# A change to a kernel

A Trainium2 kernel in Tile. Each change is traced through the code before it is run; then its result is given, and at the end why.

## The inputs

From the reference program:

~~~python
D_MODEL = 1024
BATCH = 1
SEQ = 1024
DEPTH = 1
CTX_LEN = 256
GRID_W = 64
RET_HEADS = 4
RET_DK = 128
RET_DV = 128
RET_QK = RET_HEADS * RET_DK
RET_V = RET_HEADS * RET_DV
DIFF_HEADS = 4
DIFF_HD = 64
DIFF_DV = 2 * DIFF_HD
DIFF_QK = DIFF_HEADS * 2 * DIFF_HD
DIFF_V = DIFF_HEADS * DIFF_DV
MIX_WIDTH = RET_V + DIFF_V
IN_COLS = 2 * RET_QK + 2 * RET_V + 2 * DIFF_QK + DIFF_V
D_FF = 2816
CONV_WIDTH = 3
CHUNK = 128
Q_BLOCK = 128
ROPE_BASE = 10000.0
EPS = 1e-6
GN_EPS = 1e-5
N_MOD = 6
kernel_name = "hybrid_retention_diffattn_dit_layer"
_drawn_inputs = setup_inputs
def setup_inputs(seed: int = 0) -> dict:
    key = jax.random.key(seed)
    ks = jax.random.split(key, 20)
    f32 = jnp.float32
    D = D_MODEL
    a = 5.0 + jnp.arange(RET_HEADS, dtype=f32)
    base_logit = jnp.log(2.0 ** a - 1.0)
    return {
        "x": jax.random.normal(ks[0], (BATCH, SEQ, D), f32),
        "c": jax.random.normal(ks[1], (BATCH, D), f32),
        "ctx": jax.random.normal(ks[2], (BATCH, CTX_LEN, D), f32),
        "c_ctx": jax.random.normal(ks[3], (D,), f32),
        "w_mod": jax.random.normal(ks[4], (DEPTH, D, N_MOD * D), f32) * (0.5 * D ** -0.5),
        "b_mod": jax.random.normal(ks[5], (DEPTH, N_MOD * D), f32) * 0.02,
        "norm1_g": 1.0 + 0.02 * jax.random.normal(ks[6], (DEPTH, D), f32),
        "w_in": jax.random.normal(ks[7], (DEPTH, D, IN_COLS), f32) * D ** -0.5,
        "ret_decay_logit": base_logit[None, None, :] + 0.1 * jax.random.normal(ks[8], (DEPTH, 2, RET_HEADS), f32),
        "ret_gn_g": 1.0 + 0.02 * jax.random.normal(ks[9], (DEPTH, 2, RET_V), f32),
        "diff_lambda": 0.1 * jax.random.normal(ks[10], (DEPTH, 4, DIFF_HD), f32),
        "diff_subln_g": 1.0 + 0.02 * jax.random.normal(ks[11], (DEPTH, DIFF_V), f32),
        "w_out": jax.random.normal(ks[12], (DEPTH, MIX_WIDTH, D), f32) * MIX_WIDTH ** -0.5,
        "norm2_g": 1.0 + 0.02 * jax.random.normal(ks[13], (DEPTH, D), f32),
        "w_up": jax.random.normal(ks[14], (DEPTH, D, 2 * D_FF), f32) * D ** -0.5,
        "conv_w": jax.random.normal(ks[15], (DEPTH, CONV_WIDTH, 2 * D_FF), f32) * CONV_WIDTH ** -0.5,
        "conv_b": 0.02 * jax.random.normal(ks[16], (DEPTH, 2 * D_FF), f32),
        "w_down": jax.random.normal(ks[17], (DEPTH, D_FF, D), f32) * D_FF ** -0.5,
        "final_g": 1.0 + 0.02 * jax.random.normal(ks[18], (D,), f32),
    }
def setup_inputs(seed=0):
    import zlib
    import numpy as np
    out = dict(_drawn_inputs(seed))
    spreads = {}
    factors = {'norm1_g': 6.214,
     'ret_gn_g': 8.0,
     'diff_lambda': 5.072,
     'diff_subln_g': 8.0,
     'norm2_g': 8.0,
     'conv_b': 8.0,
     'final_g': 2.903}
    for name, (base, spread) in spreads.items():
        noise = np.random.default_rng([zlib.crc32(name.encode()), seed]).standard_normal(out[name].shape)
        drawn = base * np.exp(spread * noise) if base else spread * noise
        out[name] = __import__('jax').numpy.asarray(drawn.astype(out[name].dtype))
    for name, factor in factors.items():
        out[name] = (out[name] * factor).astype(out[name].dtype)
    return out
~~~

## The kernel

This version passes the check below. Parts that the changes do not touch are left out, as marked.

~~~python
import itertools
from contextlib import ExitStack, nullcontext
import concourse.bass as bass
import concourse.tile as tile
from concourse import mybir
from concourse._compat import with_exitstack
F32 = mybir.dt.float32
F32R = mybir.dt.float32r
BF16 = mybir.dt.bfloat16
AF = mybir.ActivationFunctionType
ALU = mybir.AluOpType
AX = mybir.AxisListType
PSUM = bass.MemoryType.PSUM
DRAM = bass.MemoryType.DRAM
P = 128
D = 1024
KD = D // P
L = 1024
NT = L // P
LC = 256
NTC = LC // P
# ... lines 22 to 32 left out
COL_BMOD = 16
COL_N1 = 64
# ... lines 35 to 38 left out
NCOLS = COL_CB + 44
# ... lines 40 to 75 left out
):
    nc = tc.nc
    mm = nc.tensor.matmul
    kp = ctx.enter_context(tc.tile_pool(name="kp", bufs=1))
    edge = ctx.enter_context(tc.tile_pool(name="edge", bufs=1, side="right"))
    dr = ctx.enter_context(tc.tile_pool(name="dr", bufs=1, space=DRAM))
    cl = kp.tile([P, NCOLS], F32, name="cl")
# ... lines 83 to 104 left out
    def passes(ps, lt, rt, first, last, more=False):
        lh, ll = lt
        rh, rl = rt
        mm(ps, lh, rh, start=first, stop=False, skip_group_check=more)
        mm(ps, lh, rl, start=False, stop=False, skip_group_check=more)
        mm(ps, ll, rh, start=False, stop=last, skip_group_check=more)
# ... lines 111 to 118 left out
    M = NF // 2
    a_d = [[dr.tile([P, 2, 512], F32, name=f"ad{i}_{m}") for m in range(M)] for i in range(3)]
    a_d.append([dr.tile([P, 2, 512], F32, name=f"ad3_{m}") for m in range((M + 1) // 2)])
# ... lines 122 to 126 left out
    with ExitStack() as p1:
        pctx = p1.enter_context(ExitStack())
        first = ExitStack()
        xr = first.enter_context(tc.tile_pool(name="xr", bufs=1, side="right"))
        hp = p1.enter_context(tc.tile_pool(name="hp", bufs=1))
        psx = p1.enter_context(ExitStack())
        pst = psx.enter_context(tc.tile_pool(name="pst1", bufs=3, space=PSUM, side="right"))
        psl = p1.enter_context(ExitStack())
        ps_a = psl.enter_context(tc.tile_pool(name="psa1", bufs=2, space=PSUM))
        psbS = psx.enter_context(ExitStack())
        ps_b = psbS.enter_context(tc.tile_pool(name="psb1", bufs=3, space=PSUM))
        banks = dict(mm=itertools.cycle([ps_b] * 3 + [ps_a] * 2))
        def mm_tile(name):
            return next(banks["mm"]).tile([P, 512], F32, name=name, tag="mm")
        def tr_tile(shape, name):
            return next(banks["tr"]).tile(shape, F32, name=name, tag="tr")
        ev = p1.enter_context(tc.tile_pool(name="ev", bufs=2))
        wp = p1.enter_context(tc.tile_pool(name="wp", bufs=5))
        hT = [[hp.tile([P, KD, 512], F32R, name=f"hT{a}{i}") for i in range(2)] for a in range(2)]
        xs0 = [xr.tile([P, D], F32, name=f"xs{t}") for t in range(4)]
        cT = []
        sm = hp.tile([P, 16], F32, name="sm")
        mcol = hp.tile([P, KD, 2, 2], F32, name="mcol")
        csil = hp.tile([P, KD, 2], F32, name="csil")
        nc.scalar.activation(csil.rearrange("p k t -> p (k t)"), cl[:, COL_C : COL_C + 16], AF.Silu)
        def split_slice(src, pool):
            raw = wr.tile([P, 2, 512], F32, name="raw")
            nc.sync.dma_start(out=raw, in_=src)
            whi = pool.tile([P, 2, 512], F32R, name="whi")
            wlo = pool.tile([P, 2, 512], F32R, name="wlo")
            nc.scalar.copy(whi, raw)
            nc.vector.tensor_tensor(out=wlo, in0=raw, in1=r32(whi), op=ALU.subtract)
            return whi, wlo
        def stream_parts(b):
            sl = []
            def more():
                kk = len(sl)
                sl.append(split_slice(w_in[b][:, 2 * kk : 2 * kk + 2, :], m2p if (b, kk) in ((5, 1), (2, 3)) else wp))
            def get(k, c0, c1):
                return tuple(t[:, k % 2, c0:c1] for t in sl[k // 2])
            return get, more
        def stream_block(b):
            get, more = stream_parts(b)
            for _ in range(KD // 2):
                more()
            return get
        rp = p1.enter_context(tc.tile_pool(name="rp", bufs=1))
        late = p1.enter_context(ExitStack())
        wr = late.enter_context(tc.tile_pool(name="wr", bufs=2))
        def lat_lhs(t, k):
            return tuple(hT[a][t // 4][:, k, (t % 4) * P : (t % 4 + 1) * P] for a in range(2))
        def ctx_lhs(t, k):
            return tuple(cT[a][:, k, t * P : (t + 1) * P] for a in range(2))
# ... lines 180 to 190 left out
        def dv_row(c):
            return dv_d[c * P : (c + 1) * P, :].rearrange("p (h e) -> p h e", h=H)
        class Pair:
            def __init__(self, n):
                self.h, self.g = divmod(n, NT // 2)
                self.qk = rt.tile([P, 2, 2, P], F32, name="qk")
                nc.sync.dma_start(out=self.qk, in_=rqk_d[self.h][:, :, 2 * self.g * P : (2 * self.g + 2) * P].rearrange("p i (s l) -> p i s l", s=2))
            def score(self):
# ... lines 199 to 202 left out
                nc.gpsimd.tensor_tensor(out=self.qq, in0=self.qk[:, 0].unsqueeze(2).to_broadcast(over), in1=qd[:, self.h].unsqueeze(1).to_broadcast(over), op=ALU.mult)
                pc = tr_tile([P, 2, P], "pc2")
                for s in range(2):
                    mm(pc[:, s, :], self.qk[:, 1, s, :], self.qk[:, 0, s, :], start=True, stop=True)
                self.sc = rt.tile(over, F32, name="sc")
                nc.vector.tensor_tensor(out=self.sc, in0=pc.unsqueeze(2).to_broadcast(over), in1=dec[:, self.h].unsqueeze(1).to_broadcast(over), op=ALU.mult)
            def output(self, s):
                if s == 0:
                    self.po = tr_tile([P, 2, 2, P], "po")
                for d in range(2):
                    mm(self.po[:, s, d, :], self.sc[:, s, d, :], self.v[:, s, :], start=True, stop=False)
                    mm(self.po[:, s, d, :], self.qq[:, s, d, :], states_at[self.h][d][:, 2 * self.g + s, :], start=False, stop=True)
            def squares(self):
                self.o = rt.tile([P, 2, 2, P], F32, name="o")
                nc.scalar.copy(self.o, self.po)
# ... lines 218 to 221 left out
                nc.scalar.activation(self.ss, self.ss, AF.Identity, bias=geps)
                nc.gpsimd.tensor_tensor(out=self.ss, in0=self.ss, in1=mhalf[:, :4], op=ALU.pow)
            def gate(self):
                for i in range(4):
                    o = self.o[:, i // 2, i % 2, :]
                    nc.vector.scalar_tensor_tensor(out=o, in0=o, scalar=self.ss[:, i : i + 1], in1=gn[:, i % 2, self.h * P : (self.h + 1) * P], op0=ALU.mult, op1=ALU.mult)
                self.y = rt.tile([P, 2, P], F32, name="y")
                nc.gpsimd.tensor_tensor(out=self.y, in0=self.o[:, :, 0, :], in1=self.o[:, :, 1, :], op=ALU.add)
                last_y[:] = [nc.gpsimd.tensor_tensor(out=self.y, in0=self.y, in1=self.sg, op=ALU.mult)]
            def turn(self):
# ... lines 232 to 235 left out
                nc.scalar.copy(yr[:, 0], pt)
# ... lines 237 to 240 left out
        def states(heads):
# ... lines 242 to 246 left out
            def load_until(n):
                for i in range(len(kvs), min(n, len(seq))):
                    h, d, g, _ = seq[i]
                    kvs.append(kvs[-1] if g == 0 and d == 1 else load_kv(h, g, "kvs", 0))
# ... lines 251 to 256 left out
            yield
            ahead = scaled_keys(0)
            for i, (h, d, g, cs) in enumerate(seq):
                if i % len(one) == 0:
                    states_at[h] = [rt.tile([P, NT, P], F32, name=f"S{e}") for e in range(2)]
# ... lines 262 to 267 left out
                for c in cs:
                    mm(pu[:, c, :], ks[:, c, :], kv[:, 1, c, :], start=True, stop=True)
                for c in cs:
                    made[d] += 1
                    k = made[d] if made[d] >= 0 else NT - 1
                    dst = states_at[h][d][:, NT - 1 - k if d else k, :]
                    if last[d] is None:
                        nc.vector.tensor_copy(dst, pu[:, c, :])
                    else:
                        nc.vector.scalar_tensor_tensor(out=dst, in0=last[d], scalar=cd[:, d * H + h : d * H + h + 1], in1=pu[:, c, :], op0=ALU.mult, op1=ALU.add)
                    last[d] = dst
                yield
        def outputs():
            n_pairs, per_head = H * NT // 2, NT // 2
            pairs, more = {}, states((2, 3))
            for n in range(-2, n_pairs + 2):
# ... lines 284 to 290 left out
                if n == per_head - 1 or forming and n % 2 == 0:
                    next(more)
                yield
                if 0 <= n < n_pairs:
                    pairs[n].output(0)
                yield
                if forming:
                    next(more)
                yield
# ... lines 300 to 302 left out
                yield
                if 0 <= n - 1 < n_pairs:
                    pairs[n - 1].gate()
                if forming:
                    next(more)
                yield
                if 0 <= n - 2 < n_pairs:
                    pairs[n - 2].turn()
                yield
        side = {"g": iter(()), "rate": 0.0, "due": 0.0}
        def tick():
            side["due"] += side["rate"]
            while side["due"] >= 1.0:
                side["due"] -= 1.0
                next(side["g"], None)
        def beside(g, rate, due=0.0):
            for _ in side["g"]:
                pass
            side.update(g=g, rate=rate, due=due)
        def natural(wget, lhs, tiles, finish):
            for t in tiles:
                pt = mm_tile("pn")
                for k in range(KD):
                    passes(pt, lhs(t, k), wget(k, 0, 512), k == 0, k == KD - 1)
                    tick()
                finish(t, pt)
        def store_to(dst, func=AF.Copy, scale=1.0, c0=0, center=False):
            def fin(t, pt):
                st = ev.tile([P, 4, P], F32, name="st")
                nc.scalar.activation(st.rearrange("p h e -> p (h e)"), pt, func, scale=scale)
                if center:
                    mu = ev.tile([P, 32], F32, name="mu")[:, 0:4]
                    nc.vector.tensor_reduce(out=mu, in_=st, axis=AX.X, op=ALU.add)
                    nc.vector.tensor_scalar(out=mu, in0=mu, scalar1=1.0 / P, scalar2=None, op0=ALU.mult)
                    nc.vector.tensor_tensor(out=st, in0=st, in1=mu.unsqueeze(2).to_broadcast([P, 4, P]), op=ALU.subtract)
                nc.sync.dma_start(out=dst(c0 + t), in_=st)
            return fin
        def split_store(src, dst):
            n = src.shape[-1]
            hl = ev.tile([P, 2, 512], F32R, name="xhl")
            nc.scalar.copy(hl[:, 0, :n], src)
            nc.vector.tensor_tensor(out=hl[:, 1, :n], in0=src, in1=r32(hl[:, 0, :n]), op=ALU.subtract)
            nc.sync.dma_start(out=dst.rearrange("p m a l -> (p m) a l"), in_=r32(hl[:, :, :n]))
        def rotated(pt, dst, rtab, blk, scale, col0, h, hf):
# ... lines 347 to 351 left out
            nc.vector.scalar_tensor_tensor(out=xa, in0=pt, scalar=scale, in1=cs, op0=ALU.mult, op1=ALU.mult)
            nc.vector.tensor_tensor(out=xb, in0=xb, in1=sn, op=ALU.mult)
            nc.vector.tensor_tensor(out=xa, in0=xa, in1=xb, op=ALU.add)
            c0 = col0 + hf * 512
            if blk == 32:
                split_store(xa, dst[h][:, :, :, c0 : c0 + 512])
            else:
                nc.sync.dma_start(out=dst[h][:, c0 : c0 + 512], in_=xa)
            return xa
        def natural_copy(xa, h, hf):
            pk = pst.tile([P, 4, P], F32, name="pk", tag="tr")
# ... lines 363 to 365 left out
            nc.scalar.copy(st, pk)
            for i in range(2):
                nc.sync.dma_start(out=kvg_d[1 + 2 * hf + i][:, h, 0], in_=st[:, 2 * i : 2 * i + 2, :])
        def transposed(wget, dst, rtab, blk, scale, col0, order, nat=False):
            todo = None
            for h, hf in order:
                pt = mm_tile("pl")
                for k in range(KD):
                    passes(pt, wget(k, h * P, (h + 1) * P), tuple(hT[a][hf][:, k, :] for a in range(2)), k == 0, k == KD - 1)
                    tick()
                    if todo and k == KD - 2:
                        natural_copy(*todo)
                xa = rotated(pt, dst, rtab, blk, scale, col0, h, hf)
# ... lines 379 to 381 left out
        def modulations2():
            def load(n):
                wt = m2p.tile([P, D], F32, name="wm2", bufs=4)
                tc.keep_in_program_order(nc.sync.dma_start(out=wt, in_=w_mod2[n // KD, n % KD]))
                return wt
            wts, acc, done = [], None, None
            for n in range(4 * KD + 3):
                if n < 4 * KD:
                    wts.append(load(n))
                i, k = divmod(n - 3, KD)
                if k == 0 and n >= 3:
                    done, acc = acc, m2p.tile([P, D], F32, name="macc", bufs=2)
                    nc.gpsimd.memset(acc, 0.0)
                    tc.keep_in_program_order(nc.sync.dma_start(out=acc[0:1, :], in_=rows[:, R_BMOD + (2 + i) * D : R_BMOD + (3 + i) * D]))
                if n >= 3:
                    nc.vector.scalar_tensor_tensor(out=acc, in0=wts.pop(0), scalar=csil[:, k, 0:1], in1=acc, op0=ALU.mult, op1=ALU.add)
                if k == 3 and i > 0:
                    turned_sums(i - 1, done)
                yield
            yield
            yield
            turned_sums(3, acc)
        def turned_sums(i, acc):
            if i in (0, 3):
                dst = g1_d if i == 0 else g2_d
                for n in range(2):
                    pg = pst.tile([P, 512], F32, name="pg", tag="tr")
                    mm(pg, ones, acc[:, n * 512 : (n + 1) * 512], start=True, stop=True)
                    st = ev.tile([P, 512], F32, name="st")
                    nc.scalar.copy(st, pg)
                    nc.sync.dma_start(out=dst[:, n * 512 : (n + 1) * 512], in_=st)
            else:
                pg = pst.tile([P, KD, 2], F32, name="pg2", tag="tr")
                for d in range(KD):
                    mm(pg[:, d, :], acc[:, d * P : (d + 1) * P], ones[:, 0:2], start=True, stop=True)
                if i == 1:
                    nc.vector.tensor_copy(m2[:, 0, :], pg[:, :, 0])
                else:
                    nc.vector.tensor_scalar(out=m2[:, 1, :], in0=pg[:, :, 0], scalar1=1.0, scalar2=None, op0=ALU.add)
                    nc.vector.tensor_tensor(out=m2[:, 1, :], in0=m2[:, 1, :], in1=cl[:, COL_N2 : COL_N2 + KD], op=ALU.mult)
        by_head = [(h, hf) for h in range(H) for hf in range(2)]
        m2c = p1.enter_context(ExitStack())
        with ExitStack() as p0:
            xp = p0.enter_context(tc.tile_pool(name="xp", bufs=1))
            cz = xp.tile([P, KD, 32], F32, name="cz")
            nc.gpsimd.memset(cz, 0.0)
            nc.vector.tensor_copy(cz[:, :, 0:2], csil)
            fold = xp.tile([P, 2], F32, name="fold")
            nc.vector.tensor_tensor(out=fold, in0=ident[:, 0:2], in1=ident[:, 32:34], op=ALU.add)
            for g in (64, 96):
# ... lines 432 to 460 stand in the diff
                rsqrt(sm[:, col : col + 1], sm[:, col : col + 1], 1.0 / D, EPS, 1)
                nc.vector.tensor_scalar(out=xt, in0=xt, scalar1=sm[:, col : col + 1], scalar2=None, op0=ALU.mult)
            def modulate(tiles, d, who, hi, lo):
                n = len(tiles) * P
                pt = pst.tile([P, 512], F32, name="pt", tag="tr")
                for i, t in enumerate(tiles):
                    nc.tensor.transpose(pt[:, i * P : (i + 1) * P], t[:, d * P : (d + 1) * P], ident)
                sh = mcol[:, d, 0, who : who + 1]
                a = mcol[:, d, 1, who : who + 1]
                nc.scalar.activation(hi, pt[:, :n], AF.Identity, scale=a, bias=sh)
                tmp = xp.tile([P, 512], F32, name="tmp", bufs=2)
# ... lines 472 to 545 stand in the diff
        lg = rc.tile([P, 8], F32, name="lg")
        dec = rc.tile([P, H, 2, P], F32, name="dec")
        qd = rc.tile([P, H, 2, P], F32, name="qd")
        kd = rc.tile([P, H, 2], F32, name="kd")
        cd = rc.tile([P, 8], F32, name="cd")
        geps = rc.tile([P, 1], F32, name="geps")
        nc.vector.memset(geps, GN_EPS * P)
# ... lines 553 to 559 stand in the diff
        for h in range(H):
            pt = mm_tile("pc")
            for k in range(KD):
                passes(pt[:, :LC], wg(k, h * P, (h + 1) * P), tuple(cT[a][:, k, :] for a in range(2)), k == 0, k == KD - 1)
            split_store(pt[:, :LC], dk_d[h][:, :, :, 0:LC])
        transposed(wg, dk_d, rtab, 32, 1.0, LC, by_head[1:])
        with tc.tile_pool(name="rc0", bufs=1) as r0:
            lp = r0.tile([P, 4, 64], F32, name="lp")
            nc.sync.dma_start(out=lp.rearrange("p a b -> p (a b)"), in_=rows[0, R_LAM : R_LAM + 256].partition_broadcast(P))
            nc.sync.dma_start(out=lg, in_=rows[0, R_DEC : R_DEC + 8].partition_broadcast(P))
            mk = r0.tile([P, 2, P], F32, name="mk")
            for dst, c0, n in ((dec, K_REL, H * 2 * P), (qd, K_Q, H * 2 * P), (mk, K_M, 2 * P)):
                nc.sync.dma_start(out=dst, in_=consts[:, c0 : c0 + n].rearrange("p (h d l) -> p h d l", d=2, l=P) if dst is not mk else consts[:, c0 : c0 + n].rearrange("p (d l) -> p d l", d=2))
            nc.sync.dma_start(out=kd, in_=consts[:, K_K : K_K + 2 * H].rearrange("p (h d) -> p h d", d=2))
            nc.sync.dma_start(out=gn, in_=rows[0, R_GN : R_GN + 1024].rearrange("(d e) -> d e", d=2).partition_broadcast(P))
            lpm = r0.tile([P, 2, 64], F32, name="lpm")
            nc.vector.tensor_tensor(out=lpm, in0=lp[:, 0:4:2, :], in1=lp[:, 1:4:2, :], op=ALU.mult)
            ls = r0.tile([P, 2], F32, name="ls")
            nc.vector.tensor_reduce(out=ls, in_=lpm, axis=AX.X, op=ALU.add)
            nc.scalar.activation(ls, ls, AF.Exp)
            nc.vector.tensor_scalar(out=nlam, in0=ls[:, 1:2], scalar1=ls[:, 0:1], scalar2=LAMBDA_INIT, op0=ALU.subtract, op1=ALU.subtract)
            nc.vector.tensor_scalar(out=subg, in0=cl[:, COL_SUB : COL_SUB + H], scalar1=(1.0 - LAMBDA_INIT) * SQP, scalar2=None, op0=ALU.mult)
            ez = r0.tile([P, 8], F32, name="ez")
            zz = r0.tile([P, 8], F32, name="zz")
            z2 = r0.tile([P, 8], F32, name="z2")
            acc = r0.tile([P, 8], F32, name="acc")
            nc.vector.tensor_scalar(out=ez, in0=lg, scalar1=-1.0, scalar2=None, op0=ALU.mult)
            nc.vector.tensor_tensor(out=ez, in0=ez, in1=lg, op=ALU.min)
            nc.scalar.activation(ez, ez, AF.Exp)
            nc.vector.tensor_scalar(out=zz, in0=ez, scalar1=2.0, scalar2=None, op0=ALU.add)
            nc.vector.reciprocal(zz, zz)
            nc.vector.tensor_tensor(out=zz, in0=zz, in1=ez, op=ALU.mult)
            nc.vector.tensor_tensor(out=z2, in0=zz, in1=zz, op=ALU.mult)
            nc.vector.memset(acc, 1.0 / 19.0)
            for m in range(17, 0, -2):
                nc.vector.tensor_tensor(out=acc, in0=acc, in1=z2, op=ALU.mult)
                nc.vector.tensor_scalar(out=acc, in0=acc, scalar1=1.0 / m, scalar2=None, op0=ALU.add)
            nc.vector.tensor_tensor(out=acc, in0=acc, in1=zz, op=ALU.mult)
            nc.vector.tensor_scalar(out=lg, in0=lg, scalar1=0.0, scalar2=None, op0=ALU.min)
            nc.vector.scalar_tensor_tensor(out=lg, in0=acc, scalar=-2.0, in1=lg, op0=ALU.mult, op1=ALU.add)
            nc.vector.tensor_scalar(out=gn, in0=gn, scalar1=SQP, scalar2=None, op0=ALU.mult)
            nc.scalar.activation(cd, lg, AF.Exp, scale=float(P))
            for h in range(H):
                for d in range(2):
                    l1 = lg[:, d * H + h : d * H + h + 1]
                    nc.scalar.activation(dec[:, h, d, :], dec[:, h, d, :], AF.Exp, scale=l1)
                    nc.vector.tensor_tensor(out=dec[:, h, d, :], in0=dec[:, h, d, :], in1=mk[:, d, :], op=ALU.mult)
# ... lines 607 to 609 left out
        natural(wg, ctx_lhs, range(NTC), store_to(kvg_row(1), center=True))
        natural(wg, lat_lhs, range(NT), store_to(kvg_row(1), c0=NTC, center=True))
        wg = stream_block(1)
        natural(wg, ctx_lhs, range(NTC), store_to(kvg_row(0), scale=RET_SCALE))
        beside(iter(()), 0.0)
        pctx.close()
        m2c.close()
        rtab = load_rope(0)
        rtx = p1.enter_context(ExitStack())
        rt = rtx.enter_context(tc.tile_pool(name="rt", bufs=2, side="right"))
        transposed(wg, [q[:, 1] for q in rqk_d], rtab, 64, RET_SCALE, 0, by_head, True)
        wg = stream_block(3)
        psbS.close()
# ... lines 623 to 625 left out
        banks.update(mm=itertools.cycle([ps_a, ps_a, mm2]), tr=itertools.cycle([pst] * 3 + [tr2] * 2))
        beside(states((0, 1)), 21 / 62, 0.7)
        natural(wg, lat_lhs, range(NT), store_to(kvg_row(2), func=AF.Silu, c0=NTC))
        wg = stream_block(0)
        beside(outputs(), 1.35, -18.0)
# ... lines 631 to 634 left out
        beside(iter(()), 0.0)
        rtx.close()
        late.close()
        psx.close()
        banks["mm"] = itertools.repeat(ps_a)
        alv, alp, alk, al, alpad, alq = [aload.enter_context(tc.tile_pool(name=f"al{nm}", bufs=2, side="right", reuse_waits="tile")) for nm in ("v", "p", "k", "", "pad", "q")]
        pss = {m: aload.enter_context(tc.tile_pool(name=f"pss{m}", bufs=1, space=PSUM, side="right", reuse_waits="tile")) for m in (1, 0)}
        alpad.tile([P, 1024], F32, name="alpad", bufs=1)
        n_units = NT * H
        units = {}
        class Unit:
            def __init__(self, i):
                self.h, self.qt = divmod(i, NT)
# ... lines 648 to 651 left out
            def scores(self, m):
                self.pa[m] = pss[m].tile([P, 1536], F32, name="pA")
                qs = slice(self.qt % 4 * P, (self.qt % 4 + 1) * P)
                for c0, c1 in ((0, 512), (512, 1024), (1024, LK)):
                    for i in range(2):
                        mm(self.pa[m][:, c0:c1], self.q[:, m, i, qs], self.k[:, m, c0:c1], start=(i == 0), stop=(i == 1))
            def least(self, m):
                nc.vector.tensor_reduce(out=self.mt[:, m : m + 1], in_=self.pa[m][:, :LK], axis=AX.X, op=ALU.min)
            def exp(self, m):
                self.p[m] = alp.tile([P, LK], F32, name=f"p{m}")
                nc.scalar.activation(self.p[m], self.pa[m][:, :LK], AF.Exp, scale=-1.0, bias=self.mt[:, m : m + 1], accum_out=self.s[:, m : m + 1])
            def ratio(self):
                self.r = al.tile([P, 32], F32, name="r")[:, 0:1]
                nc.vector.reciprocal(self.r, self.s[:, 1:2])
                nc.vector.scalar_tensor_tensor(out=self.r, in0=self.r, scalar=self.s[:, 0:1], in1=nlam, op0=ALU.mult, op1=ALU.mult)
            def combine(self):
                nc.vector.scalar_tensor_tensor(out=self.p[0], in0=self.p[1], scalar=self.r, in1=self.p[0], op0=ALU.mult, op1=ALU.add)
# ... lines 669 to 672 left out
            def turned(self, g):
                if self.aT is None:
                    self.aT = at.tile([P, NKT, P], F32, name="aT")
                n = min(4, NKT - 4 * g)
                nc.scalar.copy(self.aT[:, 4 * g : 4 * g + n, :], self.pt[g][:, :n, :])
            def values(self, g):
                if g == 0:
                    self.pv = psa.tile([P, P], F32, name="pv", tag="s", bufs=2)
                for c in range(4 * g, min(4 * g + 4, NKT)):
                    mm(self.pv, self.aT[:, c, :], self.v[:, c, :], start=(c == 0), stop=(c == NKT - 1))
            def out(self):
                self.o = at.tile([P, P], F32, name="oa")
                nc.scalar.copy(self.o, self.pv)
            def square(self):
# ... lines 687 to 690 left out
                nc.gpsimd.tensor_tensor(out=self.e, in0=self.s[:, 0:1], in1=self.s[:, 0:1], op=ALU.mult)
            def rstd(self):
                nc.vector.scalar_tensor_tensor(out=self.ss, in0=self.e, scalar=EPS * P, in1=self.ss, op0=ALU.mult, op1=ALU.add)
# ... lines 694 to 702 left out
            def low(self):
                nc.vector.scalar_tensor_tensor(out=self.lo, in0=self.py, scalar=self.gain, in1=r32(self.hi), op0=ALU.mult, op1=ALU.subtract)
# ... lines 705 to 708 left out
        def load(i):
            h, qt = divmod(i, NT)
# ... lines 711 to 729 left out
        for i in range(3):
            with tc.issue_after(last_y[0].ins):
                fore.append(load(i))
# ... lines 733 to 738 left out
        psl.close()
# ... lines 740 to 743 left out
    yT = [[p.tile([P, KD, 512], F32R, name=f"yT{a}{i}") for i, p in enumerate((ypa, ypb))] for a in range(2)]
    ctx_wo = ctx.enter_context(ExitStack())
    wo = ctx_wo.enter_context(tc.tile_pool(name="wo", bufs=1))
    g1 = wo.tile([P, D], F32, name="g1")
    def out_weights(n, sl, eng=nc.sync, low=nc.vector, lag=0):
        raws = []
        for k in range(KD + lag):
            if k < KD:
                raw = wo.tile([P, 512], F32, name="woraw", bufs=4)
                eng.dma_start(out=raw, in_=w_out[n][:, k, :])
                raws.append(raw)
            yield
            if k >= lag:
                whi = wo.tile([P, 512], F32R, name="wohi", bufs=9)
                wlo = wo.tile([P, 512], F32R, name="wolo", bufs=9)
                nc.scalar.copy(whi, raws[k - lag])
                low.tensor_tensor(out=wlo, in0=raws[k - lag], in1=r32(whi), op=ALU.subtract)
                sl.append((whi, wlo))
    wo_first = []
    wo_gen = out_weights(0, wo_first, nc.gpsimd, nc.gpsimd, 2)
    with ExitStack() as p2:
        at = p2.enter_context(tc.tile_pool(name="at", bufs=2))
# ... lines 766 to 768 left out
        for n in range(n_units + 8):
# ... lines 770 to 775 left out
            if n in (8, 10, 12, 14):
                a, i = divmod(n // 2 - 4, 2)
# ... lines 778 to 785 left out
            if n + 3 < n_units:
                after = units[n - 5].pool_ins if n >= 5 else last_va[0]
                with tc.issue_after(after.ins):
                    fore.append(load(n + 3))
        in_order(start)
    aload.close()
    ctx_r = ctx.enter_context(ExitStack())
    wst = ctx_r.enter_context(tc.tile_pool(name="wst", bufs=2, side="right"))
    wop = ctx_r.enter_context(tc.tile_pool(name="wop", bufs=6, side="right"))
    psA = ctx_r.enter_context(tc.tile_pool(name="psA", bufs=4, space=PSUM))
    def split_op(src):
        hi = wop.tile([P, 4, P], F32R, name="whi")
        lo = wop.tile([P, 4, P], F32R, name="wlo")
        nc.scalar.copy(hi, src)
        nc.vector.tensor_tensor(out=lo, in0=src, in1=r32(hi), op=ALU.subtract)
        return hi, lo
    def raw_load(name, src, pool=None):
        o = (pool or wst).tile([P, KD, P], F32, name=name)
        nc.sync.dma_start(out=o, in_=src)
        return o
    def product(ps, op, tt, first):
        hi, lo = op
        for k in range(4):
            passes(ps, (hi[:, k, :], lo[:, k, :]), (tt[0][:, k, :], tt[1][:, k, :]), first and k == 0, k == 3, not first)
# ... lines 810 to 812 left out
    x1hp = rawp.enter_context(tc.tile_pool(name="x1h", bufs=1, side="right"))
    rwp = rawp.enter_context(tc.tile_pool(name="rwp", bufs=1, side="right"))
    pstS = ExitStack()
    pst = pstS.enter_context(tc.tile_pool(name="pst3", bufs=2, space=PSUM, side="right"))
    x1lS = ExitStack()
    x1lp = x1lS.enter_context(tc.tile_pool(name="x1l", bufs=1, side="right"))
    xo = x1lS.enter_context(tc.tile_pool(name="xo", bufs=1, side="right"))
    x1 = [(x1lp if t < 4 else x1hp).tile([P, D], F32, name=f"x1_{t}") for t in range(NT)]
    raw0 = rwp.tile([P, KD, 512], F32, name="raw0")
    sm2 = rwp.tile([P, 64], F32, name="sm2")
    for t in range(NT):
        nc.sync.dma_start(out=x1[t], in_=x[t * P : (t + 1) * P, :])
    def norm2(t):
        nc.sync.dma_start(out=x1_d[t], in_=x1[t])
        sq = xo.tile([P, D], BF16, name="sq2")
        nc.scalar.activation(sq, x1[t], AF.Square, accum_out=sm2[:, t : t + 1])
        rsqrt(sm2[:, t : t + 1], sm2[:, t : t + 1], 1.0 / D, EPS, 1)
        nc.vector.tensor_scalar(out=x1[t], in0=x1[t], scalar1=sm2[:, t : t + 1], scalar2=None, op0=ALU.mult)
    def turned(hf, d, raw, on_act):
        pt = pst.tile([P, 512], F32, name="pt3", tag="tr")
# ... lines 833 to 861 left out
    with ExitStack() as p3:
        ps = p3.enter_context(tc.tile_pool(name="ps3", bufs=2, space=PSUM))
        for n in range(2):
# ... lines 865 to 867 left out
            for t in range(NT):
# ... lines 869 to 872 left out
                dst = x1[t][:, n * 512 : (n + 1) * 512]
# ... lines 874 to 920 left out
        return (next(bank_cycle) if pool is None else pool).tile([P, 512], F32, name=name, tag="bank")
# ... lines 922 to 939 left out
    chain, second, first, fifth, third = {}, {}, {}, {}, {}
# ... lines 941 to 959 left out
    beside(iter(()), 0.0)
    tmpS.close()
    rawp.close()
    bank_cycle = itertools.cycle([psC] * 2 + [psB] * 2 + [psA] * 4)
    with ExitStack() as p4:
        up = p4.enter_context(tc.tile_pool(name="up", bufs=2, side="right", reuse_waits="tile"))
        def conv(u, idx):
            w = [cl[:, COL_CW + i * 44 + idx : COL_CW + i * 44 + idx + 1] for i in range(3)]
            t = up.tile([P, L], F32, name="tconv", bufs=4)
            nc.scalar.activation(t, u, AF.Identity, scale=w[1], bias=cl[:, COL_CB + idx : COL_CB + idx + 1])
            nc.vector.scalar_tensor_tensor(out=t[:, 1:], in0=u[:, : L - 1], scalar=w[0], in1=t[:, 1:], op0=ALU.mult, op1=ALU.add)
            nc.vector.scalar_tensor_tensor(out=t[:, : L - 1], in0=u[:, 1:], scalar=w[2], in1=t[:, : L - 1], op0=ALU.mult, op1=ALU.add)
            return t
        third_b = p4.enter_context(tc.tile_pool(name="third_b", bufs=1, side="right", reuse_waits="tile"))
        raws.append(up_load(NSUM))
        held = {}
        def down_operands(j, g):
            m, odd = divmod(j, 2)
# ... lines 978 to 987 left out
            nc.vector.tensor_tensor(out=s21[:, 1, :], in0=held["hi"], in1=hi, op=ALU.add)
# ... lines 989 to 992 left out
        class Block:
# ... lines 994 to 998 left out
            def begin(self):
# ... lines 1000 to 1006 left out
                self.ua = first[j] if j in first else first_sum(self.chain, second[j])
                self.ub = up.tile([P, L], F32, name="ub")
            def middle(self):
                j = self.j
                product(self.chain, self.op("p6"), T2, False)
                nc.scalar.copy(self.ua[:, 512:], self.chain)
                if j < NSUM:
                    self.third, self.fifth = third[j], fifth[j]
                    nc.vector.tensor_tensor(out=self.ua[:, 512:], in0=self.fifth, in1=self.ua[:, 512:], op=ALU.add)
# ... lines 1016 to 1019 left out
                nc.scalar.copy(self.ub[:, 512:], self.chain)
                nc.vector.tensor_tensor(out=self.ub[:, 512:], in0=self.fifth, in1=self.ub[:, 512:], op=ALU.add)
            def end(self):
# ... lines 1023 to 1025 left out
                nc.vector.tensor_tensor(out=self.ua[:, 512:], in0=self.third, in1=self.ua[:, 512:], op=ALU.add)
                nc.scalar.copy(self.ub[:, :512], self.chain)
            def gated(self):
# ... lines 1029 to 1031 left out
                nc.vector.tensor_tensor(out=ta, in0=ta, in1=tb, op=ALU.mult)
                down_operands(self.j, ta)
        last = None
        for j in range(NF):
            if NSUM < j + 1 < NF:
                raws.append(up_load(j + 1))
            blk = Block(j)
            blk.begin()
            if last is not None:
# ... lines 1041 to 1045 left out
        C = 512
# ... lines 1047 to 1051 left out
        def step(pd, a, b, first, last, more=False, ts=range(4)):
            for t in ts:
                passes(pd[t], tuple(g[:, t * P : (t + 1) * P] for g in a), b, first, last, more)
        c1 = [bank(f"c1_{t}", psB if t < 2 else psC) for t in range(4)]
        c2 = [bank(f"c2_{t}", psA) for t in range(4)]
        for m in range(2):
            pa = flat(raw_load("wra", a_d[0][m].rearrange("p c (a b) -> p (c a) b", b=P)))
            pb = wst.tile([P, KD, P], F32, name="wrb")
# ... lines 1060 to 1065 left out
    ctx_t.close()
    ctx_y.close()
    ctx_ya.close()
    with ExitStack() as p5:
        dop = p5.enter_context(tc.tile_pool(name="dop", bufs=2, side="right", reuse_waits="tile"))
        fin = p5.enter_context(tc.tile_pool(name="fin", bufs=1, side="right", reuse_waits="tile"))
        wres = p5.enter_context(tc.tile_pool(name="wres", bufs=1, reuse_waits="tile"))
        slots = itertools.cycle(("wra", "wrb"))
        def a_pair(i, m, n=2, alone=False):
            raw = raw_load(next(slots), a_d[i][m].rearrange("p c (a b) -> p (c a) b", b=P)) if n == 2 else wst.tile([P, KD, P], F32, name=next(slots))
            if n == 1:
                nc.sync.dma_start(out=raw[:, 0:4, :], in_=a_d[i][m][:, 0, :].rearrange("p (a b) -> p a b", b=P))
            raw = flat(raw)[:, : n * C]
            if alone:
                return [split1(raw[:, c * C : (c + 1) * C]) for c in range(n)]
            o = dop.tile([P, 2, 2 * C], F32R, name="ghl")
            nc.scalar.copy(o[:, 0, : n * C], raw)
            nc.vector.tensor_tensor(out=o[:, 1, : n * C], in0=raw, in1=r32(o[:, 0, : n * C]), op=ALU.subtract)
# ... lines 1084 to 1104 left out
        acc = [fin.tile([P, D], F32, name=f"acc{t}") for t in range(NT)]
        g2bc = fin.tile([P, D], F32, name="g2bc")
        nc.sync.dma_start(out=g2bc, in_=g2_d)
        fg = fin.tile([P, D], F32, name="fg")
        nc.sync.dma_start(out=fg, in_=rows[0, R_FG : R_FG + D].partition_broadcast(P))
        sm4 = fin.tile([P, NT, 2], F32, name="sm4")
        halves = [slice(0, C), slice(C, D)]
        def keep(pd, r, c):
            for t in range(4):
                nc.scalar.copy(acc[4 * r + t][:, halves[c]], pd[t])
        def add_to(pd, r, c):
            for t in range(4):
                dst = acc[4 * r + t][:, halves[c]]
                nc.vector.tensor_tensor(out=dst, in0=pd[t], in1=dst, op=ALU.add)
        def residual(t, c, src=None):
            xt = fin.tile([P, C], F32, name="x1t", bufs=4)
            nc.sync.dma_start(out=xt, in_=x1_d[t][:, halves[c]])
            dst = acc[t][:, halves[c]]
            nc.vector.tensor_tensor(out=dst, in0=dst if src is None else src, in1=g2bc[:, halves[c]], op=ALU.mult)
            nc.vector.tensor_tensor(out=dst, in0=dst, in1=xt, op=ALU.add)
            jk = fin.tile([P, C], BF16, name="jk", bufs=2)
            nc.scalar.activation(jk, dst, AF.Square, accum_out=sm4[:, t, c : c + 1])
        def rstd(t):
            nc.vector.tensor_tensor(out=sm4[:, t, 0:1], in0=sm4[:, t, 0:1], in1=sm4[:, t, 1:2], op=ALU.add)
            rsqrt(sm4[:, t, 0:1], sm4[:, t, 0:1], 1.0 / D, EPS, 1)
        def scaled(t, c0, c1_):
            x_ = acc[t][:, c0:c1_]
            nc.vector.scalar_tensor_tensor(out=x_, in0=x_, scalar=sm4[:, t, 0:1], in1=fg[:, c0:c1_], op0=ALU.mult, op1=ALU.mult)
# ... lines 1133 to 1150 left out
        for m in range(M):
# ... lines 1152 to 1156 left out
            nc.scalar.copy(hi, W[m, 1, 0])
            less(lo, W[m, 1, 0], r32(hi))
            T4s.append((hi, lo))
        add_to(c1, 1, 1)
        add_to(c2, 0, 1)
        def rows_before(m):
            if m < 4:
                residual(m, 1)
                rstd(m)
                scaled(m, 0, D)
                residual(4 + m, 1)
                dst = acc[4 + m][:, C:]
                nc.vector.tensor_tensor(out=dst, in0=dst, in1=fg[:, C:], op=ALU.mult)
# ... lines 1170 to 1199 left out
    for kind, hd in ((0, 128), (1, 64)):
        nf = hd // 4
        inv = np.power(f(10000.0), -np.arange(nf, dtype=f) / f(nf)).astype(f)
        ang = np.concatenate([row[:, None] * inv, col[:, None] * inv], axis=-1)
        cs, sn = np.cos(ang).astype(f).T, np.sin(ang).astype(f).T
        cs, sn = (np.repeat(t, P // hd, axis=0) for t in (cs, sn))
        rope[:, kind, 0] = np.concatenate([cs, cs], axis=0)
        rope[:, kind, 1] = np.concatenate([-sn, sn], axis=0)
    return k, rope.transpose(0, 1, 2, 3)
def lay_out(inputs):
    import numpy as np
    a = {k: np.asarray(v) for k, v in inputs.items()}
    def col(v):
        return v.reshape(-1, P).T
    c2 = np.stack([col(a["c"].reshape(-1)), col(a["c_ctx"].reshape(-1))], axis=-1).reshape(P, 16)
    cols = np.concatenate(
        [c2, col(a["b_mod"][0]), col(a["norm1_g"][0]), col(a["norm2_g"][0]), col(a["diff_subln_g"][0]),
         col(a["conv_w"][0].reshape(-1)), col(a["conv_b"][0])], axis=1)
    rows = np.concatenate(
        [a["b_mod"][0], a["ret_gn_g"][0].reshape(-1), a["final_g"].reshape(-1),
         a["ret_decay_logit"][0].reshape(-1), a["diff_lambda"][0].reshape(-1)])[None, :]
    consts, rope = shape_constants()
    def kmajor(w, nb):
        k, n = w.shape
        return w.reshape(k // P, P, nb, n // nb).transpose(2, 1, 0, 3)
    w_in = kmajor(a["w_in"][0], 7)
    pairs = w_in[4:6].reshape(2, P, KD, H, 2, 64).swapaxes(4, 5)
    w_in = np.concatenate([w_in[:4], pairs.reshape(2, P, KD, 512), w_in[6:]])
    arrays = {
        "x": a["x"][0],
        "ctxt": a["ctx"][0],
        "cols": cols,
# ... lines 1232 to 1238 stand in the diff
        "w_up": kmajor(a["w_up"][0], 2 * NF),
        "w_down": a["w_down"][0].reshape(NF, P, D),
    }
    return {k: np.ascontiguousarray(v) for k, v in arrays.items()}
def kernel(**inputs):
    import concourse.bacc as bacc
    from concourse.bass_utils import run_bass_kernel_spmd
    arrays = lay_out(inputs)
    nc = bacc.Bacc("TRN2", target_bir_lowering=False, num_devices=1)
    args = [nc.dram_tensor(n, v.shape, mybir.dt.from_np(v.dtype), kind="ExternalInput").ap() for n, v in arrays.items()]
    out = nc.dram_tensor("out_0_dram", (L, D), F32, kind="ExternalOutput").ap()
    with tile.TileContext(nc) as tc:
        kernel_body(tc, *args, out)
    r = run_bass_kernel_spmd(nc, [arrays], core_ids=[0])
    return r.results[0]["out_0_dram"].reshape(1, L, D)
~~~

## The check

Each version is built for the chip and then run in the instruction-level simulator with its race detector on. The run must end, and the outputs must be finite and agree with the reference within bounds. A version can fail by a data race, a semaphore race, a deadlock, NaN or inf, wrong values, a read of memory that it has not written, or a refusal by the build. The simulator fills memory that was never written with NaN and refuses most reads of bytes that still belong to an earlier tile. Tile gives a tile its slot at its first write; tiles of one tag take their slots in the order in which the code first writes them, while other ready work may be reordered; a deadlock over slots is found when the kernel is built. The race detector takes semaphore waits and drains, with what follows from them, as order. Queue order serves between TensorE's matmuls and transposes, except in the row-tile case below; on another engine it does not order a compute instruction's write after an earlier compute instruction's read, whatever the distance. It also counts as data races, when nothing orders them, two engines on one PSUM bank and 32-partition quadrant, reads included; two matmuls from different row tiles of one tiling mode into one bank and quadrant; and two Pool instructions in which different Q7 cores both read or both write the same 16 partitions, the cores being counted from each operand's start partition. A wait on an engine's compute instruction covers its earlier compute instructions. Most reads of SBUF or PSUM bytes last written under another tensor's name are refused, padding included.

## Change 1, to the kernel above

~~~diff
--- before.py
+++ after.py
@@ -432,29 +432,24 @@
                 nc.vector.tensor_tensor(out=fold, in0=fold, in1=ident[:, g : g + 2], op=ALU.add)
             bsc = xp.tile([P, KD], F32, name="bsc", bufs=7)
             nc.vector.tensor_scalar(out=bsc, in0=cl[:, COL_BMOD + 8 : COL_BMOD + 16], scalar1=1.0, scalar2=None, op0=ALU.add)
-            def mod_part(i, q, between=None):
+            def mod_load(d, q):
+                wt = xp.tile([P, 4, 2 * P], F32, name="wt", bufs=5)
+                nc.sync.dma_start(out=wt, in_=w_mod[d][:, 4 * q : 4 * q + 4, :])
+                wts[d, q] = wt
+            def mod_part(d, q):
                 if q == 0:
-                    mods[i] = mm_tile("pr")
-                raw = []
-                for kk in (2 * q, 2 * q + 1):
-                    raw.append(xp.tile([P, 2, 512], F32, name="wt", tag="xt", bufs=5))
-                    nc.sync.dma_start(out=raw[-1], in_=w_mod[i][:, 2 * kk : 2 * kk + 2, :])
-                    if between is not None and kk % 2 == 0:
-                        between()
+                    mods[d] = mm_tile("pr")
+                wt = wts.pop((d, q))
                 for g in range(4):
-                    mm(mods[i][32 * g : 32 * g + 32, :], cz[:, 4 * q + g, :], raw[g // 2][:, g % 2, :], start=(q == 0), stop=(q == 1))
-            def mod_columns(i):
-                d0, s = 4 * (i // 2), 1 - i % 2
-                rw = xp.tile([P, 512], F32, name="rw", bufs=2)
-                nc.scalar.copy(rw, mods[i])
-                pm = pst.tile([P, 4, 2], F32, name="pm", tag="tr")
-                for j in range(4):
+                    mm(mods[d][32 * g : 32 * g + 32, : 2 * P], cz[:, 4 * q + g, :], wt[:, g, :], start=(q == 0), stop=(q == 1))
+            def mod_columns(d):
+                rw = xp.tile([P, 2 * P], F32, name="rw", bufs=2)
+                nc.scalar.copy(rw, mods[d][:, : 2 * P])
+                pm = pst.tile([P, 2, 2], F32, name="pm", tag="tr")
+                for j in range(2):
                     mm(pm[:, j, :], rw[:, j * P : (j + 1) * P], fold, start=True, stop=True)
-                dst = mcol[:, d0 : d0 + 4, s, :]
-                bias = bsc[:, d0 : d0 + 4] if s else cl[:, COL_BMOD + d0 : COL_BMOD + d0 + 4]
-                nc.vector.tensor_tensor(out=dst, in0=pm, in1=bias.unsqueeze(2).to_broadcast([P, 4, 2]), op=ALU.add)
-                if s:
-                    nc.vector.tensor_tensor(out=dst, in0=dst, in1=cl[:, COL_N1 + d0 : COL_N1 + d0 + 4].unsqueeze(2).to_broadcast([P, 4, 2]), op=ALU.mult)
+                nc.vector.tensor_scalar(out=mcol[:, d, 1, :], in0=pm[:, 1, :], scalar1=bsc[:, d : d + 1], scalar2=cl[:, COL_N1 + d : COL_N1 + d + 1], op0=ALU.add, op1=ALU.mult)
+                nc.vector.tensor_scalar(out=mcol[:, d, 0, :], in0=pm[:, 0, :], scalar1=cl[:, COL_BMOD + d : COL_BMOD + d + 1], scalar2=None, op0=ALU.add)
             def normalize(xt, col):
                 sq = xp.tile([P, D], BF16, name="sq", bufs=1)
                 nc.scalar.activation(sq, xt, AF.Square, accum_out=sm[:, col : col + 1])
@@ -472,74 +467,87 @@
                 nc.vector.tensor_scalar(out=tmp[:, :n], in0=pt[:, :n], scalar1=a, scalar2=sh, op0=ALU.mult, op1=ALU.add)
                 eng = nc.gpsimd if d % 2 else nc.vector
                 eng.tensor_tensor(out=lo, in0=tmp[:, :n], in1=r32(hi), op=ALU.subtract)
-            mods = {}
+            mods, wts = {}, {}
             wget, more = stream_parts(6)
+            xc = []
+            xs1 = [xp.tile([P, D], F32, name=f"xs1_{t}") for t in range(4)]
             def load_row(t):
-                nc.sync.dma_start(out=xs0[t], in_=x[t * P : (t + 1) * P, :])
-            def first_latents(half):
-                for d in range(4 * half, 4 * half + 4):
-                    modulate(xs0, d, 0, hT[0][0][:, d, :], hT[1][0][:, d, :])
+                nc.sync.dma_start(out=xs0[t] if t < 4 else xs1[t - 4], in_=x[t * P : (t + 1) * P, :])
+            def latents(half, d):
+                modulate((xs0, xs1)[half], d, 0, hT[0][half][:, d, :], hT[1][half][:, d, :])
             def part_products(t, k):
                 passes(part[t], lat_lhs(t, k), wget(k, 0, 512), k == 0, k == KD - 1)
                 tick()
-            def other_rows():
-                xc, xs = [], []
-                for t in range(NTC):
-                    xc.append(xp.tile([P, D], F32, name=f"xc{t}"))
-                    nc.sync.dma_start(out=xc[t], in_=ctxt[t * P : (t + 1) * P, :])
-                for t in range(4, 8):
-                    xs.append(xp.tile([P, D], F32, name="xt", tag="xt", bufs=5))
-                    nc.sync.dma_start(out=xs[-1], in_=x[t * P : (t + 1) * P, :])
+            def second_rows():
+                for t in range(4):
+                    normalize(xs1[t], 6 + t)
+                    yield
+                for d in range(KD):
+                    latents(1, d)
+                    yield
+            def ctx_rows():
                 for t in range(NTC):
                     normalize(xc[t], t)
-                    yield
-                for t in range(4, 8):
-                    normalize(xs[t - 4], 2 + t)
                     yield
                 for d in range(KD):
                     modulate(xc, d, 1, cT[0][:, d, :], cT[1][:, d, :])
                     yield
-                for d in range(KD):
-                    modulate(xs, d, 0, hT[0][1][:, d, :], hT[1][1][:, d, :])
-                    yield
             store = store_to(dv_row, c0=NTC)
-            for i in range(2):
-                for q in range(2):
-                    t = 2 * i + q
-                    mod_part(i, q, lambda: load_row(t))
-                    normalize(xs0[t], 2 + t)
-                    if i:
-                        more()
-                mod_columns(i)
-            mod_part(2, 0)
-            first_latents(0)
+            mod_load(0, 0)
+            for t in range(3):
+                load_row(t)
+            mod_load(0, 1)
+            load_row(3)
+            more()
+            for n in range(2, 5):
+                mod_load(*divmod(n, 2))
+            for q in range(2):
+                mod_part(0, q)
+            mod_load(2, 1)
+            for t in range(4):
+                normalize(xs0[t], 2 + t)
+            mod_columns(0)
+            latents(0, 0)
+            for q in range(2):
+                mod_part(1, q)
+            mod_columns(1)
+            latents(0, 1)
+            more()
             part = [mm_tile("pn") for _ in range(4)]
-            for k in range(4):
-                for t in range(4):
-                    part_products(t, k)
-                if k == 0:
-                    mod_part(2, 1)
-                    mod_columns(2)
-                if k == 1:
-                    mod_part(3, 0)
-                if k == 2:
-                    mod_part(3, 1)
-                    mod_columns(3)
-            more()
-            more()
-            first_latents(1)
-            first.close()
-            cp = pctx.enter_context(tc.tile_pool(name="cp", bufs=1, side="right"))
-            cT.extend(cp.tile([P, KD, LC], F32R, name=f"cT{a}") for a in range(2))
-            beside(other_rows(), 0.9, 0.0)
-            for ts in ((0, 1), (2,), (3,)):
-                for k in range(4, KD):
-                    for t in ts:
-                        part_products(t, k)
-                for t in ts:
-                    store(t, part[t])
-            side["rate"] = 0.6
-            natural(wget, ctx_lhs, range(NTC), store_to(dv_row))
+            for k in range(KD):
+                n = k + 2
+                if k == 5:
+                    beside(second_rows(), 0.9)
+                if k == 6:
+                    first.close()
+                    cp = pctx.enter_context(tc.tile_pool(name="cp", bufs=1, side="right"))
+                    cT.extend(cp.tile([P, KD, LC], F32R, name=f"cT{a}") for a in range(2))
+                    for t in range(NTC):
+                        xc.append(xp.tile([P, D], F32, name="xc", tag="wt", bufs=5))
+                        nc.sync.dma_start(out=xc[t], in_=ctxt[t * P : (t + 1) * P, :])
+                if n + 1 < KD:
+                    for q in range(2):
+                        mod_load(n + 1, q)
+                if k in (1, 2):
+                    load_row(2 * k + 2)
+                    load_row(2 * k + 3)
+                if k in (1, 3):
+                    more()
+                part_products(0, k)
+                if n < KD:
+                    mod_part(n, 0)
+                part_products(1, k)
+                if n < KD:
+                    mod_part(n, 1)
+                part_products(2, k)
+                if n < KD:
+                    mod_columns(n)
+                    latents(0, n)
+                part_products(3, k)
+            for t in range(4):
+                store(t, part[t])
+            beside(ctx_rows(), 0.7)
+            natural(wget, lat_lhs, range(4, 6), store)
             beside(iter(()), 0.0)
         rc = late.enter_context(tc.tile_pool(name="rc", bufs=1))
         gn = rc.tile([P, 2, 512], F32, name="gn")
@@ -553,7 +561,8 @@
         m2p = m2c.enter_context(tc.tile_pool(name="m2p", bufs=1))
         pad(m2p, 128)
         rtab = load_rope(1)
-        natural(wget, lat_lhs, range(4, NT), store)
+        natural(wget, lat_lhs, range(6, NT), store)
+        natural(wget, ctx_lhs, range(NTC), store_to(dv_row))
         wg = stream_block(5)
         beside(modulations2(), 37 / 156)
         transposed(wg, dk_d, rtab, 32, 1.0, LC, by_head[:1])
@@ -1232,7 +1241,7 @@
         "rows": rows,
         "consts": consts,
         "rope": rope,
-        "w_mod": kmajor(a["w_mod"][0][:, : 2 * D], 4)[[2, 0, 3, 1]],
+        "w_mod": kmajor(a["w_mod"][0][:, : 2 * D].reshape(D, 2, KD, P).transpose(0, 2, 1, 3).reshape(D, 2 * D), KD),
         "w_mod2": a["w_mod"][0][:, 2 * D :].reshape(KD, P, 4, D).transpose(2, 0, 1, 3),
         "w_in": w_in,
         "w_out": kmajor(a["w_out"][0], 2),
~~~

### Trace

1. Diff, hunk by hunk.
   - `mod_load(d, q)` is new. It takes a tag `wt` tile `[P, 4, 256]` F32 (4 KiB per partition, bufs 5), filled by a sync DMA.
   - `mod_part` and `mod_columns` now run once per 128-column block d (8 blocks, not 4 groups). Each block takes one `mm_tile("pr")`, and `rw` shrinks to `[P, 256]`.
   - `mcol` is written by two `tensor_scalar` instructions.
   - `xs1_0..3` are new `xp` tiles. `xc` moves onto tag `wt`.
   - `other_rows` is split into `second_rows` and `ctx_rows`.
   - The main sequence is rewritten: two blocks come before `part`, and six come inside the k loop.
   - `natural` for the last latent tiles and the context is redistributed.
   - `w_mod` on the host is regrouped as 8 blocks of (shift, scale).

2. Host layout. `reshape(D, 2, KD, P).transpose(0, 2, 1, 3)` puts shift block d and then scale block d in columns 256d..256d+255. `kmajor(.., KD)` gives `[8, P, KD, 256]`, so `w_mod[d][:, 4*q : 4*q+4, :]` is `[P, 4, 256]`, the shape of `wt`. `pm[:, 0, :]` is then shift and goes to `mcol[:, d, 0, :]`; `pm[:, 1, :]` gets `+ bsc` and `* COL_N1`, as the removed code did. The values agree.

3. Operands. `tensor_scalar` on VectorE reads one PSUM tensor and one or two `[P, 1]` fp32 scalars from SBUF. The Trainium skill's PSUM page allows one PSUM tensor input and does not count pointer scalars, so both forms are legal. The four matmuls of `mod_part` each write one 32-partition quadrant; q = 0 starts all four and q = 1 adds. The first-matmul clear covers only the quadrants written, so the four groups do not disturb one another.

4. Does every `wt` exist before use? The first loads are (0,0), (0,1), then n = 2, 3, 4 gives (1,0), (1,1), (2,0): five slots. (2,1) is the sixth and waits for `mod_part(0, ..)`, which precedes it in the code. In the loop, `n + 1 < KD` loads block k+3 for k = 0..4, that is 3..7. At k = 0 the tiles (3,0) and (3,1) reuse the slots of (0,1) and (1,0), whose readers come earlier. `xc` at k = 6 follows all sixteen loads. The `wts.pop` keys all exist.

5. Weight slices of block 6. `more()` runs at the start, before `part`, and at k = 1 and k = 3, giving `sl[0..3]`. `wget(k)` needs `sl[k // 2]`: k = 2 needs `sl[1]`, k = 4 needs `sl[2]`, k = 6 needs `sl[3]`. Each is made in time. Four tiles fit in `wp` with bufs 5.

6. Is `xs0` closed too early? `first.close()` runs at k = 6. The last `latents(0, n)` has n = 7, at k = 5. `cp` is opened after that, and `cT` is written only by `ctx_rows`, which starts after the loop. Nothing reads `cT` before then.

7. PSUM pools of tag `mm`. `banks = dict(mm=itertools.cycle([ps_b] * 3 + [ps_a] * 2))`, with `psb1` at bufs 3 and `psa1` at bufs 2. `mm_tile` fixes the pool at the call by `next(banks["mm"])`. Starting from the head of the cycle, the new calls are:
   - 1, `mods[0]`: b
   - 2, `mods[1]`: b
   - 3, `part[0]`: b
   - 4, `part[1]`: a
   - 5, `part[2]`: a
   - 6, `part[3]`: b
   - 7, `mods[2]` (k = 0): b
   - 8, `mods[3]` (k = 1): b
   - 9, `mods[4]` (k = 2): a
   - 10, `mods[5]` (k = 3): a
   - 11 and 12, `mods[6]` and `mods[7]`: b

   The old calls were `mods[0..2]` on b, `part` on a, a, b, b, and `mods[3]` on b. That left one b slot for the modulation, so the old sequence fitted.

8. Who holds what? `part[0]` and `part[3]` hold two of the b slots. `mods[2]` takes the third and gives it back after `nc.scalar.copy(rw, mods[d][:, : 2 * P])`; `mods[3]` can then have it if any free slot serves. Pool `psa1` is full: `part[1]` gets its slot at its first write, `part_products(1, 0)`, and `part[2]` at `part_products(2, 0)`, both at k = 0. `mods[4]` is first written at k = 2, later in the same tag and pool, so it cannot go in ahead of them.

9. Can `part[1]` or `part[2]` be released before `mods[4]` is needed? Their last readers are `store(t, part[t])`, after the k loop, and these depend on the products up to `k == KD - 1`. `part_products(1, 4)` reads `lat_lhs(1, 4)`, that is `hT[0][0][:, 4, ...]` and `hT[1][0][:, 4, ...]`. Those bytes are written only by `latents(0, 4)`, whose `modulate` takes its scale and bias from `mcol[:, 4, ..]`. `mod_columns(4)` writes that from `mods[4]`. The ring is: `mods[4]` waits for a `psa1` slot, the slot waits for the store of `part[1]` or `part[2]`, the store waits for the k = 4 product, and that product waits for `mods[4]`.

10. Could the cycle start elsewhere, since lines 83–104, 111–118 and 180–190 are left out? `part` takes four consecutive places of the five. If the skipped place is a b, `part` fills both a slots; if it is an a, `part` fills all three b slots. `mods[2]..mods[7]` are the next six calls and visit every place of the cycle. One of them therefore asks for the full pool at every offset, and all six are needed by products that `part` still awaits. The only printed change of `banks` comes much later, after `psbS.close()`. The ring stands.

11. Remaining places. `beside(second_rows(), 0.9)` starts at k = 5, and `beside(ctx_rows(), 0.7)` first drains it, so `hT[.][1]` is written before `natural(.., range(4, 6), store)`. `beside(iter(()), 0.0)` drains `ctx_rows` before the context product. `xp` gains 16 KiB for `xs1` and loses 8 KiB of `xc` and 2 KiB of `rw`. The total cannot be formed from the printed lines.

12. Weighing. The layout, operands, `wt` slots, weight slices and row lifetimes all close. The slot ring on the `psa1` banks does not depend on timing: four long-lived accumulators fill one of the two pools, and a modulation tile that they need is sent to that pool. The forecast is that the build finds no way to place `mods[4]` and reports a deadlock.

Verdict before the run: it deadlocks (chance of passing: 4 in 100).

### Result

The version deadlocked.

~~~text
DeadlockException: Deadlock detected!
Tile pr_403 (needed by I-404, InstMatmult from kernel.py::444) is waiting for a slot of tag 'mm' of pool 'psa1' (bufs=2); all of that tag's slots are held by pn_301, pn_302.
Tile wt_486 (needed by I-487, InstDMACopy from kernel.py::437) is waiting for a slot of tag 'wt' (without tag= or offset=, a tile's tag is its name) of pool 'xp' (bufs=5); all of that tag's slots are held by wt_345, wt_347, wt_394, wt_396, wt_484.
Tile rtab0_2045 (needed by I-2047, InstDMACopy from kernel.py::183) is waiting for a slot of tag 'rtab0' (without tag= or offset=, a tile's tag is its name) of pool 'rp' (bufs=1); all of that tag's slots are held by rtab0_839.
Tile rtab1_2046 (needed by I-2048, InstDMACopy from kernel.py::183) is waiting for a slot of tag 'rtab1' (without tag= or offset=, a tile's tag is its name) of pool 'rp' (bufs=1); all of that tag's slots are held by rtab1_840.
Tile pr_528 (needed by I-529, InstMatmult from kernel.py::444) is waiting for a slot of tag 'mm' of pool 'psb1' (bufs=3); all of that tag's slots are held by pn_300, pn_303, pr_491.
Tile raw_973 (needed by I-974, InstDMACopy from kernel.py::154) is waiting for a slot of tag 'raw' (without tag= or offset=, a tile's tag is its name) of pool 'wr' (bufs=2); all of that tag's slots are held by raw_961, raw_967.
Tile whi_969 (needed by I-971, InstTensorCopy from kernel.py::157) is waiting for a slot of tag 'whi' (without tag= or offset=, a tile's tag is its name) of pool 'wp' (bufs=5); all of that tag's slots are held by whi_212, whi_296, whi_353, whi_443, whi_957.
If the tiles on a line above must be live at the same time, raise bufs= for their tag or give some of them another tag.
  line 1259, in kernel: with tile.TileContext(nc) as tc:
~~~

## Trying a fix

Steps 8 and 9 found this ring: `pr_403` (`mods[4]`), needed by I-404, waits for tag `mm` of `psa1`, bufs 2, held by `pn_301` and `pn_302`, `part[1]` and `part[2]`. A repair must keep every modulation tile off the pool that `part` fills.

~~~diff
--- before.py
+++ after.py
@@ -439,5 +439,5 @@
             def mod_part(d, q):
                 if q == 0:
-                    mods[d] = mm_tile("pr")
+                    mods[d] = ps_b.tile([P, 512], F32, name="pr", tag="mm")
                 wt = wts.pop((d, q))
                 for g in range(4):
@@ -514,5 +514,5 @@
             latents(0, 1)
             more()
-            part = [mm_tile("pn") for _ in range(4)]
+            part = [(ps_a, ps_b)[t // 2].tile([P, 512], F32, name="pn", tag="mm") for t in range(4)]
             for k in range(KD):
                 n = k + 2
~~~

`part` now holds both `psa1` banks and two of three in `psb1`; all `pr` tiles share what remains there, each freed by its copy into `rw`. `mods[0]` and `mods[1]` are copied out before `part[2]` and `part[3]` need their slots. The later cycle only shifts phase among short-lived tiles. The other waits in the message look like followers of this ring. The risks left are the `xp` space total and a fault in left-out lines. Chance of passing: 84 in 100.

The patched version passed the check.

The run confirms that the ring is gone, that the other waits went with it and that `xp` fits; it did not reach a chip. The patch cures the fault for the check and keeps the change. The two pools have five `mm` slots in all, so the four `part` tiles leave one for the `mods` tiles of the loop wherever they are placed; the patch sends every `mods` tile to the pool that has it. Neither hunk was tested alone. "must keep every modulation tile off" is too strong: blocks 0 and 1 finish before `part`, so they do not matter.

## Why change 1 failed

The deciding rule comes from the code and the message: a tile waits until a slot of its tag in its own pool is released, and a free slot in another pool of the rotation does not serve, since `mm_tile` fixes the pool at the call. Before the change, only one modulation tile was requested after `part`, and its turn fell on the pool that still had a slot.

On a chip. The build stops while the instructions are being ordered, so no program exists and nothing reaches a chip.

The trace in hindsight. The forecast was right, and by the real cause. Step 9 decided it, on the slot count of steps 7 and 8.

One remark in step 10 is false: it calls the change of `banks` after `psbS.close()` the only printed one, but `banks["mm"] = itertools.repeat(ps_a)` is printed after `psx.close()` too. Both come long after the loop, so the ring is untouched. Step 1 is loose: `mod_part` is called twice per block, once for each q.

Step 10 rested on left-out lines for the start of the cycle and closed that by covering every offset; the message agrees with step 7's count. Step 11 could not form the `xp` total; the patched version keeps `xs1` and passed, so the space sufficed. Step 4 followed the `wt` slots in code order, and the patched version leaves that tag as it was and passed, so the `wt_486` wait was a consequence of the stalled block 4, not a second cause.

To carry over. When a change requests more short-lived tiles from a rotation over several pools while long-lived accumulators hold slots there, number every call, map it to its pool, and ask whether the accumulators' release depends on a tile sent to a pool they have filled.
